# A change to a kernel

A Trainium2 kernel in Tile. Each change is traced through the code before it is run; then its result is given, and at the end why.

## The inputs

From the reference program:

~~~python
D_MODEL = 2048
BATCH = 1
SEQ = 512
DEPTH = 1
HEAD_DIM = 64
D_MIX = D_MODEL
SWA_HEADS = D_MIX // (2 * HEAD_DIM)
SWA_KV_HEADS = SWA_HEADS // 4
SB_HEADS = D_MIX // (2 * HEAD_DIM)
GQA_GROUP = SWA_HEADS // SWA_KV_HEADS
WINDOW = 128
BLOCK = 128
N_BUCKETS = 32
MAX_DISTANCE = 128
D_FF = 4 * D_MODEL
EPS = 1e-6
SWA_Q_W = SWA_HEADS * HEAD_DIM
SWA_KV_W = SWA_KV_HEADS * HEAD_DIM
SB_W = SB_HEADS * HEAD_DIM
D_IN = SWA_Q_W + 2 * SWA_KV_W + 3 * SB_W
D_CAT = SWA_Q_W + SB_W
kernel_name = "hymba_swa_sink_stickbreaking_sqrelu"
_drawn_inputs = setup_inputs
def setup_inputs(seed: int = 0) -> dict:
    key = jax.random.key(seed)
    ks = jax.random.split(key, 13)
    f32 = jnp.float32
    x = jax.random.normal(ks[0], (BATCH, SEQ, D_MODEL), f32)
    norm_attn_g = 1.0 + 0.02 * jax.random.normal(ks[1], (DEPTH, D_MODEL), f32)
    w_in = jax.random.normal(ks[2], (DEPTH, D_MODEL, D_IN), f32) * D_MODEL ** -0.5
    q_norm_g = 1.0 + 0.02 * jax.random.normal(ks[3], (DEPTH, HEAD_DIM), f32)
    k_norm_g = 1.0 + 0.02 * jax.random.normal(ks[4], (DEPTH, HEAD_DIM), f32)
    sinks = 0.5 * jax.random.normal(ks[5], (DEPTH, SWA_HEADS), f32)
    rel_bias = 0.5 * jax.random.normal(ks[6], (N_BUCKETS, SWA_HEADS), f32)
    swa_out_g = 1.0 + 0.02 * jax.random.normal(ks[7], (DEPTH, SWA_Q_W), f32)
    sb_out_g = 1.0 + 0.02 * jax.random.normal(ks[8], (DEPTH, SB_W), f32)
    w_out = jax.random.normal(ks[9], (DEPTH, D_CAT, D_MODEL), f32) * D_CAT ** -0.5
    norm_mlp_g = 1.0 + 0.02 * jax.random.normal(ks[10], (DEPTH, D_MODEL), f32)
    w_up = jax.random.normal(ks[11], (DEPTH, D_MODEL, D_FF), f32) * D_MODEL ** -0.5
    w_down = jax.random.normal(ks[12], (DEPTH, D_FF, D_MODEL), f32) * D_FF ** -0.5
    return {"x": x, "norm_attn_g": norm_attn_g, "w_in": w_in, "q_norm_g": q_norm_g,
            "k_norm_g": k_norm_g, "sinks": sinks, "rel_bias": rel_bias,
            "swa_out_g": swa_out_g, "sb_out_g": sb_out_g, "w_out": w_out,
            "norm_mlp_g": norm_mlp_g, "w_up": w_up, "w_down": w_down}
def setup_inputs(seed=0):
    import zlib
    import numpy as np
    out = dict(_drawn_inputs(seed))
    spreads = {}
    factors = {'q_norm_g': 4.68,
     'k_norm_g': 5.938,
     'sinks': 31.144,
     'swa_out_g': 76.833,
     'sb_out_g': 80.678,
     'norm_mlp_g': 14.3}
    for name, (base, spread) in spreads.items():
        noise = np.random.default_rng([zlib.crc32(name.encode()), seed]).standard_normal(out[name].shape)
        drawn = base * np.exp(spread * noise) if base else spread * noise
        out[name] = __import__('jax').numpy.asarray(drawn.astype(out[name].dtype))
    for name, factor in factors.items():
        out[name] = (out[name] * factor).astype(out[name].dtype)
    return out
~~~

## The kernel

This version passes the check below. Parts that the changes do not touch are left out, as marked.

~~~python
import math
from collections import deque
from contextlib import ExitStack
from functools import partial
import numpy as np
import concourse.bass as bass
import concourse.tile as tile
from concourse import mybir
from concourse._compat import with_exitstack
F32 = mybir.dt.float32
F32R = mybir.dt.float32r
AF = mybir.ActivationFunctionType
ALU = mybir.AluOpType
AX = mybir.AxisListType
PSUM = bass.MemoryType.PSUM
DRAM = bass.MemoryType.DRAM
P = 128
T = 512
NT = T // P
D = 2048
KD = D // P
DFF = 8192
DH = 64
NH = 16
NB = 32
QW, KVW, SBW = 1024, 256, 1024
O1, O2, O3, O4, O5 = QW, QW + KVW, QW + 2 * KVW, QW + 2 * KVW + SBW, QW + 2 * KVW + 2 * SBW
EPS = 1e-6
NEG = -1.0e30
RV = 384
LAG = 11
CHAIN = 3
LN_SCALE = 2.0 ** -44
def bias_select():
    max_exact = NB // 2
    d = np.arange(P)
    ratio = np.maximum(d, 1).astype(np.float32) / max_exact
    large = max_exact + (np.log(ratio) / math.log(128 / max_exact) * (NB - max_exact)).astype(np.int32)
    bucket = np.where(d < max_exact, d, np.minimum(large, NB - 1))
    e = np.zeros((NB + 1, RV), np.float32)
    for i in range(RV):
        dist = 255 - i
        if 0 <= dist < P:
            e[bucket[dist], i] = 1.0
        else:
            e[NB, i] = NEG
    return e
@with_exitstack
def hymba_layer(ctx: ExitStack, tc: tile.TileContext, x, norm_attn_g, w_in, q_norm_g, k_norm_g,
# ... lines 50 to 54 left out
    const = ctx.enter_context(tc.tile_pool(name="const", bufs=1))
    dram = ctx.enter_context(tc.tile_pool(name="dram", bufs=1, space=DRAM))
    wst = ctx.enter_context(tc.tile_pool(name="wst", bufs=4))
    whl = ctx.enter_context(tc.tile_pool(name="whl", bufs=4))
    sm = ctx.enter_context(tc.tile_pool(name="sm", bufs=4))
    pp = ctx.enter_context(tc.tile_pool(name="pp", bufs=4, space=PSUM))
    pa = ctx.enter_context(tc.tile_pool(name="pa", bufs=4, space=PSUM))
    odd, even, attn = ExitStack(), ExitStack(), ExitStack()
    big = {1: odd.enter_context(tc.tile_pool(name="big1", bufs=KD // 2)),
           0: even.enter_context(tc.tile_pool(name="big0", bufs=KD // 2))}
    edge = ctx.enter_context(tc.tile_pool(name="edge", bufs=1, side="right"))
    edge.tile([P, 120], F32, name="pad_right")
    once = attn.enter_context(tc.tile_pool(name="once", bufs=1, side="right"))
    qkp = attn.enter_context(tc.tile_pool(name="qkp", bufs=7, side="right"))
    vp = attn.enter_context(tc.tile_pool(name="vp", bufs=8, side="right"))
    wtp = attn.enter_context(tc.tile_pool(name="wtp", bufs=2, side="right"))
    wk = attn.enter_context(tc.tile_pool(name="wk", bufs=2, side="right"))
    def bank(name):
        return pa.tile([P, 512], F32, tag="pa", name=name)
    def split(st, hi, lo):
        cast = nc.scalar.copy(out=hi, in_=st)
        nc.vector.tensor_tensor(out=lo, in0=st, in1=hi.bitcast(F32), op=ALU.subtract)
        return cast
    def wchunk(load, name, perm=None):
        st = wst.tile([P, 2, 512], F32, tag="st", name=f"st_{name}")
        load(st)
        hi = whl.tile([P, 2, 512], F32R, tag="hi", name=f"hi_{name}")
        lo = whl.tile([P, 2, 512], F32R, tag="lo", name=f"lo_{name}")
        if perm is None:
            split(st, hi, lo)
        else:
# ... lines 86 to 90 left out
        return hi, lo
    last_in = [None]
    def cols(w, c0):
        v = w.rearrange("(k p) c -> p k c", p=P)
        def load(st, c):
            last_in[0] = nc.sync.dma_start(out=st, in_=v[:, 2 * c:2 * c + 2, c0:c0 + 512])
        return lambda c: partial(load, c=c)
    def mm3(ps, a, b, first, last):
        (ah, al), (bh, bl) = a, b
        nc.tensor.matmul(ps, ah, bh, start=first, stop=False)
        nc.tensor.matmul(ps, ah, bl, start=False, stop=False)
        nc.tensor.matmul(ps, al, bh, start=False, stop=last)
    ident = const.tile([P, P], F32, name="ident")
    nc.scalar.dma_start(out=ident, in_=eye)
    NG = 50
    gT = const.tile([P, NG], F32, name="gT")
    gin = wk.tile([16, P], F32, tag="wb", name="gin")
    nc.scalar.dma_start(out=gin, in_=norm_attn_g.rearrange("o (k p) -> (o k) p", p=P))
    xv = x.rearrange("(t p) c -> p t c", p=P)
    ss1 = const.tile([P, NT, 4], F32, name="ss1")
    hT = []
    kv_src = cols(w_in, O1)
    def xblock(n):
        xb = wtp.tile([P, NT, 512], F32, tag="wt", name=f"xb{n}")
        if n == 0:
            nc.sync.dma_start(out=xb[:, :, 0:256], in_=xv[:, :, 0:256])
            kv_parts.append(wchunk(kv_src(0), "kv0"))
            nc.sync.dma_start(out=xb[:, :, 256:512], in_=xv[:, :, 256:512])
        else:
            nc.sync.dma_start(out=xb, in_=xv[:, :, n * 512:(n + 1) * 512])
        return xb
    def xpose(n, xb):
        for kk in range(4):
            k = 4 * n + kk
            tr = bank(f"xt{k}")
            for t in range(NT):
                nc.tensor.transpose(tr[:, t * P:(t + 1) * P], xb[:, t, kk * P:(kk + 1) * P], ident)
            h = big[k % 2].tile([P, 2, T], F32R, tag="big", name=f"hT{k}")
            nc.scalar.mul(out=h[:, 0], in_=tr, mul=gT[:, k:k + 1])
            nc.vector.scalar_tensor_tensor(out=h[:, 1], in0=tr, scalar=gT[:, k:k + 1],
                                           in1=h[:, 0].bitcast(F32), op0=ALU.mult, op1=ALU.subtract)
            hT.append(h)
    def xsquares(n, xb):
        for t in range(NT):
            junk = wk.tile([P, 512], F32, tag="wd", name=f"jx{n}_{t}")
            nc.scalar.activation(out=junk, in_=xb[:, t], func=AF.Square, accum_out=ss1[:, t, n:n + 1])
    kv_parts = []
    gps = bank("gps")
    nc.tensor.transpose(gps[:, 0:16], gin, ident[0:16, 0:16])
    nc.vector.tensor_copy(out=gT[:, 0:16], in_=gps[:, 0:16])
    xbs = [xblock(0)]
    ps_kv = [pp.tile([P, 512], F32, tag="pp", name=f"ps_kv{m}") for m in range(4)]
    def kv_products(n, parts):
        for cc, (hi, lo) in enumerate(parts):
            for m in range(4):
                ms = slice(m * P, (m + 1) * P)
                for kk in range(2):
                    k = 4 * n + 2 * cc + kk
                    mm3(ps_kv[m], (hi[:, kk, ms], lo[:, kk, ms]), (hT[k][:, 0], hT[k][:, 1]), k == 0, k == KD - 1)
    for n in range(4):
        if n:
            kv_parts = [wchunk(kv_src(2 * n), f"kv{2 * n}")]
        if n + 1 < 4:
            xbs.append(xblock(n + 1))
        kv_parts.append(wchunk(kv_src(2 * n + 1), f"kv{2 * n + 1}"))
        xpose(n, xbs[n])
        if n + 1 < 4:
            kv_products(n, kv_parts)
        xsquares(n, xbs[n])
    graw = wk.tile([NG, P], F32, tag="wa", name="graw")
# ... lines 161 to 168 left out
    nc.tensor.transpose(gps2[:, 0:NG], graw, ident[0:NG, 0:NG])
    nc.vector.tensor_copy(out=gT[:, 16:NG], in_=gps2[:, 16:NG])
    nc.vector.tensor_scalar(out=gT[:, 48:49], in0=gT[:, 48:49], scalar1=0.125, scalar2=None, op0=ALU.mult)
    lnb = const.tile([P, 1], F32, name="lnb")
    nc.vector.memset(lnb, 0.5 * math.log(LN_SCALE))
    epsb = const.tile([P, 1], F32, name="epsb")
    nc.vector.memset(epsb, EPS * LN_SCALE)
    c15 = const.tile([P, 1], F32, name="c15")
    nc.vector.memset(c15, 1.5)
    ones2 = const.tile([P, 2], F32, name="ones2")
    nc.vector.memset(ones2, 1.0)
    bo32 = wk.tile([P, P], F32, tag="wb", name="bo32")
    nc.vector.memset(bo32, 0.0)
    for s in range(2):
        nc.vector.memset(bo32[s * DH:(s + 1) * DH, s * DH:(s + 1) * DH], 1.0 / DH)
    bo = const.tile([P, P], F32R, name="bo")
    nc.vector.tensor_copy(out=bo, in_=bo32)
    def rsqrt(ms, y, t1):
        nc.scalar.activation(out=y, in_=ms, func=AF.Ln, scale=LN_SCALE)
        nc.scalar.activation(out=y, in_=y, func=AF.Exp, scale=-0.5, bias=lnb)
        nc.scalar.square(out=t1, in_=y)
        nc.vector.tensor_tensor(out=t1, in0=ms, in1=t1, op=ALU.mult)
        nc.vector.tensor_scalar(out=t1, in0=t1, scalar1=-0.5, scalar2=1.5, op0=ALU.mult, op1=ALU.add)
        nc.vector.tensor_tensor(out=y, in0=y, in1=t1, op=ALU.mult)
    def rnorm(sums, n, r, name):
        ms = sm.tile([P, NT], F32, tag="ms", name=f"ms_{name}")
        t1 = sm.tile([P, NT], F32, tag="t1", name=f"t1_{name}")
        nc.vector.tensor_scalar(out=ms, in0=sums, scalar1=1.0 / n, scalar2=EPS, op0=ALU.mult, op1=ALU.add)
        rsqrt(ms, r, t1)
    def spread(r, dst, name):
        ps = bank(f"sp_{name}")
        for t in range(NT):
            nc.tensor.transpose(ps[:, t * P:(t + 1) * P], r[:, t:t + 1].broadcast_to([P, P]), ident)
        nc.vector.tensor_copy(out=dst, in_=ps)
    r1 = const.tile([P, NT], F32, name="r1")
    r1s = sm.tile([P, NT], F32, tag="rs", name="r1s")
    nc.vector.tensor_reduce(out=r1s, in_=ss1, axis=AX.X, op=ALU.add)
    rnorm(r1s, D, r1, "r1")
    rbc = once.tile([P, T], F32, name="rbc")
    spread(r1, rbc, "r1")
    kv_products(3, kv_parts)
    sel_sb = wk.tile([NB + 1, RV], F32, tag="wc", name="sel_sb")
    nc.scalar.dma_start(out=sel_sb, in_=sel)
    rb = const.tile([NB + 1, NH], F32, name="rb")
    nc.vector.memset(rb, 1.0)
    nc.scalar.dma_start(out=rb[0:NB], in_=rel_bias)
    sink = const.tile([P, NH], F32, name="sink")
# ... lines 216 to 218 left out
    rv = wk.tile([NH, RV], F32, tag="we", name="rv")
    nc.vector.tensor_copy(out=rv, in_=bps[0:NH, 0:RV])
    skew = dram.tile([NH, P, RV], F32, name="skew")
    nc.scalar.dma_start(out=skew, in_=rv.rearrange("h (o i) -> h o i", o=1).broadcast_to([NH, P, RV]))
    def bias_ap(h):
        a = skew[h]
        return bass.AP(tensor=a.tensor, offset=a.offset + P - 1, ap=[[RV - 1, P], [1, 2 * P]])
    chains, units, flight, clock = [], deque(), deque(), [0]
    def enqueue(pair_units):
        for u in pair_units:
            units.append((clock[0] + LAG, u))
    def pump():
        clock[0] += 1
        chains[:] = [g for g in chains if next(g, None) is not None]
        if clock[0] % 2:
            begun = bool(units) and units[0][0] <= clock[0]
            if begun:
                begin, end = units.popleft()[1]
                begin()
                flight.append(end)
            flight.append(None) if not begun and flight else None
        elif len(flight) > 1:
            end = flight.popleft()
            if flight[0] is None:
                flight.clear()
            end()
    def drain():
        while units or flight:
            pump()
    def group_T(src, name, evac, perm=None, after=None):
        ps, done = [pp.tile([P, 512], F32, tag="pp", name=f"ps_{name}{m}") for m in range(4)], []
        for c in range(KD // 2):
            hi, lo = wchunk(src(c), f"{name}{c}", perm)
            for m in range(4):
                ms = slice(m * P, (m + 1) * P)
                for kk in range(2):
                    k = 2 * c + kk
                    mm3(ps[m], (hi[:, kk, ms], lo[:, kk, ms]), (hT[k][:, 0], hT[k][:, 1]),
                        k == 0, k == KD - 1)
                if c == KD // 2 - 1:
                    done.append(evac(m, ps[m]))
                if m % 2:
                    pump()
# ... lines 262 to 264 left out
    def hilo(src, o):
        nc.scalar.copy(out=o[:, 0], in_=src)
        nc.gpsimd.tensor_tensor(out=o[:, 1], in0=src, in1=o[:, 0].bitcast(F32), op=ALU.subtract)
    def evacuated(ps, by, name):
        f = wk.tile([P, T], F32, tag="nf", bufs=4, name=f"f_{name}")
        nc.vector.scalar_tensor_tensor(out=f, in0=ps, scalar=by, in1=rbc, op0=ALU.mult, op1=ALU.mult)
        return f
    def normed(ps, gcol, name):
        qf = evacuated(ps, 1.0, name)
        o = qkp.tile([P, 2, T], F32R, tag="qk", name=f"hl_{name}")
        def chain():
            sq = wk.tile([P, T], F32, tag="wb", name=f"sq_{name}")
            nc.scalar.square(out=sq, in_=qf)
            sh = wk.tile([P, T], F32R, tag="wc", name=f"sh_{name}")
            nc.scalar.copy(out=sh, in_=sq)
            sl = wk.tile([P, T], F32R, tag="wd", name=f"sl_{name}")
            nc.vector.tensor_tensor(out=sl, in0=sq, in1=sh.bitcast(F32), op=ALU.subtract)
            for _ in range(CHAIN):
                yield True
            mp = bank(f"mp_{name}")
            nc.tensor.matmul(mp, bo, sh, start=True, stop=False)
            nc.tensor.matmul(mp, bo, sl, start=False, stop=True)
            y = wk.tile([P, T], F32, tag="wc", name=f"y_{name}")
            t1 = wk.tile([P, T], F32, tag="wd", name=f"qt_{name}")
            nc.scalar.activation(out=y, in_=mp, func=AF.Ln, scale=LN_SCALE, bias=epsb)
            nc.scalar.activation(out=y, in_=y, func=AF.Exp, scale=-0.5, bias=lnb)
            nc.scalar.square(out=t1, in_=y)
            nc.vector.scalar_tensor_tensor(out=t1, in0=mp, scalar=EPS, in1=t1, op0=ALU.add, op1=ALU.mult)
            nc.scalar.activation(out=t1, in_=t1, func=AF.Identity, scale=-0.5, bias=c15)
            nc.vector.scalar_tensor_tensor(out=qf, in0=qf, scalar=gT[:, gcol:gcol + 1], in1=y,
                                           op0=ALU.mult, op1=ALU.mult)
            nc.vector.tensor_tensor(out=qf, in0=qf, in1=t1, op=ALU.mult)
            hilo(qf, o)
        g = chain()
        next(g)
        chains.append(g)
        return o
    def scaled(ps, by, name):
        f = evacuated(ps, by, name)
        o = qkp.tile([P, 2, T], F32R, tag="qk", name=f"hl_{name}")
        hilo(f, o)
        return o
    oscr = dram.tile([2 * 8, P, T], F32, name="oscr")
    const.tile([P, 24], F32, name="pad_left")
    sm.tile([P, 32], F32, tag="pad", bufs=1, name="pad_small")
    S = [once.tile([P, T], F32, name=f"S{b}") for b in range(2)]
    def finish_o(av, branch, c, keep=False):
        if c == 0:
            nc.scalar.square(out=S[branch], in_=av)
        else:
            sq = wk.tile([P, T], F32, tag="we", name=f"osq{branch}_{c}")
            nc.scalar.square(out=sq, in_=av)
            nc.gpsimd.tensor_tensor(out=S[branch], in0=S[branch], in1=sq, op=ALU.add)
        if keep:
            return parts(av, branch, c)
        o = wk.tile([P, T], F32, tag="we", name=f"o{branch}_{c}")
        nc.scalar.copy(out=o, in_=av)
        nc.sync.dma_start(out=oscr[8 * branch + c], in_=o)
        return None
    def parts(src, branch, c):
        g = gT[:, 32 + 8 * branch + c:33 + 8 * branch + c]
        o = big[branch].tile([P, 2, T], F32R, tag="big", name=f"ohl{branch}_{c}")
        nc.scalar.mul(out=o[:, 0], in_=src, mul=g)
        nc.vector.scalar_tensor_tensor(out=o[:, 1], in0=src, scalar=g, in1=o[:, 0].bitcast(F32),
                                       op0=ALU.mult, op1=ALU.subtract)
        return o
    def fetch(branch, c):
        f = wk.tile([P, T], F32, tag="we", name=f"of{branch}_{c}")
        nc.sync.dma_start(out=f, in_=oscr[8 * branch + c])
        return parts(f, branch, c)
    def kv_evac(m, ps):
        if m < 2:
            return normed(ps, 49, f"k{m}")
        return evacuated(ps, 1.0, f"v{m}")
    kT0, kT1, vf0, vf1 = [kv_evac(m, ps_kv[m]) for m in range(4)]
    kT = [kT0, kT1]
    va = [vp.tile([P, KVW], F32, tag="v", name=f"va{t}") for t in range(NT)]
    def va_turn():
        yield True
        for t in range(NT):
            tr = bank(f"vt{t}")
            for m, f in enumerate((vf0, vf1)):
                nc.tensor.transpose(tr[:, m * P:(m + 1) * P], f[:, t * P:(t + 1) * P], ident)
            nc.vector.tensor_copy(out=va[t], in_=tr[:, 0:KVW])
    chains.append(va_turn())
    def swa_pair(g, m, q, turned):
        c = 4 * g + m
        k = kT[g]
        heads = (8 * g + m, 8 * g + m + 4)
        bias = []
        def load_bias():
            bias.append(wk.tile([P, 2, 2 * P], F32, tag="bias", bufs=4, name=f"bias{c}"))
            with tc.issue_after(last_in[0].ins):
                for s in range(2):
                    nc.sync.dma_start(out=bias[0][:, s], in_=bias_ap(heads[s]))
        prs_of = {}
        def scores(hf):
            sc = [bank(f"sc{c}_{hf}{s}") for s in range(2)]
            for nn in range(2):
                n = 2 * hf + nn
                k0 = max(n - 1, 0) * P
                o0 = nn * 256 if n else P
                for a, b in ((0, 0), (0, 1), (1, 0)):
                    for s in range(2):
                        rows = slice(s * DH, (s + 1) * DH)
                        nc.tensor.matmul(sc[s][:, o0:o0 + 256], q[rows, a, n * P:(n + 1) * P],
                                         k[rows, b, k0:k0 + 256],
                                         start=(a == 0 and b == 0), stop=(a == 1))
            return sc
        def softmax(hf, sc):
            prs = []
            bt = bias[0]
            for s in range(2):
                h = heads[s]
                pr = wk.tile([P, 2, 256], F32, tag=("wa", "wb")[s], name=f"pr{c}_{hf}{s}")
                scv = sc[s].rearrange("p (n k) -> p n k", n=2)
                if hf == 0:
                    nc.gpsimd.memset(pr[:, 0, 0:P], NEG)
                    nc.vector.tensor_tensor(out=pr[:, 0, P:], in0=scv[:, 0, P:], in1=bt[:, s, P:], op=ALU.add)
                    nc.vector.tensor_tensor(out=pr[:, 1], in0=scv[:, 1], in1=bt[:, s], op=ALU.add)
                else:
                    nc.vector.tensor_tensor(out=pr, in0=scv,
                                            in1=bt[:, s:s + 1].broadcast_to([P, 2, 256]), op=ALU.add)
                mx = sm.tile([P, 2], F32, tag="mx", name=f"mx{c}_{hf}{s}")
                nc.vector.tensor_reduce(out=mx, in_=pr, axis=AX.X, op=ALU.max)
                nm = sm.tile([P, 2], F32, tag="nm", name=f"nm{c}_{hf}{s}")
                nc.vector.tensor_scalar(out=nm, in0=mx, scalar1=sink[:, h:h + 1], scalar2=-1.0,
                                        op0=ALU.max, op1=ALU.mult)
                den = sm.tile([P, 2], F32, tag="den", name=f"den{c}_{hf}{s}")
                es = sm.tile([P, 2], F32, tag="es", name=f"es{c}_{hf}{s}")
                for nn in range(2):
                    nc.scalar.activation(out=pr[:, nn], in_=pr[:, nn], func=AF.Exp, bias=nm[:, nn:nn + 1],
                                         accum_out=den[:, nn:nn + 1])
                nc.scalar.activation(out=es, in_=nm, func=AF.Exp, bias=sink[:, h:h + 1])
                nc.vector.tensor_tensor(out=den, in0=den, in1=es, op=ALU.add)
                nc.vector.reciprocal(out=den, in_=den)
                for nn in range(2):
                    nc.gpsimd.tensor_scalar(out=pr[:, nn], in0=pr[:, nn], scalar1=den[:, nn:nn + 1],
                                            scalar2=1.0, op0=ALU.mult, op1=ALU.mult)
                prs.append(pr)
            return prs
        def turn(hf, prs):
            b0 = 1 if hf == 0 else 0
            f0 = 0 if hf == 0 else 3 * P
            for s in range(2):
                tr = bank(f"ptr{c}_{hf}{s}")
                prf = prs[s].rearrange("p n k -> p (n k)")
                for b in range(b0, 4):
                    nc.tensor.transpose(tr[:, b * P:(b + 1) * P], prf[:, b * P:(b + 1) * P], ident)
                nc.vector.tensor_copy(out=turned[m][:, s, f0:f0 + (4 - b0) * P], in_=tr[:, b0 * P:])
        def begin(hf):
            if hf == 0:
                load_bias()
            prs_of[hf] = softmax(hf, scores(hf))
        def end(hf):
            if hf == 0:
                turned[m] = wtp.tile([P, 2, 7 * P], F32, tag="wt", name=f"pt{c}")
            turn(hf, prs_of.pop(hf))
            if hf == 0 or m % 2 == 0:
                return
            for s in range(2):
                kv = slice((2 * g + s) * DH, (2 * g + s + 1) * DH)
                av = bank(f"av{c}_{s}")
                for j in (0, 2, 1, 3):
                    n = min(256, T - j * P)
                    for r in range(2):
                        nc.tensor.matmul(av[r * DH:(r + 1) * DH, j * P:j * P + n], va[j][:, kv],
                                         turned[m - 1 + r][:, s, j * 256:j * 256 + n],
                                         start=(j == 0), stop=(j == 3))
                finish_o(av, 0, 4 * g + 2 * s + m // 2)
        return [(partial(begin, hf), partial(end, hf)) for hf in range(2)]
    qperm = (lambda st: st.rearrange("p (s m d) -> p m s d", s=2, m=4, d=DH),
             lambda st: st.rearrange("p (m s d) -> p m s d", s=2, m=4, d=DH))
    for g in range(2):
        qs = group_T(cols(w_in, 512 * g), f"qa{g}_", lambda m, ps, g=g: normed(ps, 48, f"q{g}{m}"), perm=qperm)
        turned = {}
        for m in range(4):
            enqueue(swa_pair(g, m, qs[m], turned))
    def v_group(o):
        ps = [pp.tile([P, 512], F32, tag="pp", name=f"ps_v{o}{t}") for t in range(NT)]
        src = cols(w_in, O5 + 512 * o)
        vs = []
        for c in range(KD // 2):
            hi, lo = wchunk(src(c), f"v{o}_{c}")
            for t in range(NT):
# ... lines 450 to 453 left out
                if c == KD // 2 - 1:
                    v = vp.tile([P, 512], F32, tag="v", name=f"v{o}_{t}")
                    nc.scalar.mul(out=v, in_=ps[t], mul=r1[:, t:t + 1])
                    vs.append(v)
                if t % 2:
                    pump()
        return vs
    def sb_pair(c, q, k, vs, keep):
        wt, ws_of = [], {}
        def scores(i):
            wn = max((i + 1) * P, 256)
            sc = [bank(f"z{c}_{i}{s}") for s in range(2)]
            for a, b in ((0, 0), (0, 1), (1, 0)):
                for s in range(2):
                    rows = slice(s * DH, (s + 1) * DH)
                    nc.tensor.matmul(sc[s][:, 0:wn], q[rows, a, i * P:(i + 1) * P], k[rows, b, 0:wn],
                                     start=(a == 0 and b == 0), stop=(a == 1))
            return sc
        def weights(i, sc):
            w = (i + 1) * P
            dg = slice(i * P, (i + 1) * P)
            ws = []
            for s in range(2):
                z = sc[s][:, 0:w]
                a = wk.tile([P, 512], F32, tag=("wa", "wc")[s], name=f"a{c}_{i}{s}")[:, 0:w]
                b = wk.tile([P, 512], F32, tag=("wb", "wd")[s], name=f"b{c}_{i}{s}")[:, 0:w]
                nc.scalar.copy(out=b, in_=z)
                nc.scalar.activation(out=a, in_=z, func=AF.Abs)
                nc.scalar.activation(out=a, in_=a, func=AF.Exp, scale=-1.0)
                nc.scalar.activation(out=a, in_=a, func=AF.Ln, bias=1.0)
                nc.vector.scalar_tensor_tensor(out=a, in0=z, scalar=0.0, in1=a, op0=ALU.max, op1=ALU.add)
                nc.gpsimd.affine_select(out=a[:, dg], in_=a[:, dg], pattern=[[-1, P]], compare_op=ALU.is_gt,
                                        fill=0.0, base=0, channel_multiplier=1)
                nc.vector.tensor_tensor_scan(out=a[:, ::-1], data0=ones2[:, 0:1].broadcast_to([P, w]),
                                             data1=a[:, ::-1], initial=0.0, op0=ALU.mult, op1=ALU.add)
                nc.vector.tensor_tensor(out=b, in0=b, in1=a, op=ALU.subtract)
                nc.gpsimd.affine_select(out=b[:, dg], in_=b[:, dg], pattern=[[-1, P]], compare_op=ALU.is_gt,
                                        fill=NEG, base=0, channel_multiplier=1)
                nc.scalar.activation(out=b, in_=b, func=AF.Exp)
                ws.append(b)
            return ws
        def turn(i, ws):
            w = (i + 1) * P
            for s in range(2):
                tr = bank(f"wtr{c}_{i}{s}")
                for j in range(i + 1):
                    nc.tensor.transpose(tr[:, j * P:(j + 1) * P], ws[s][:, j * P:(j + 1) * P], ident)
                nc.vector.tensor_copy(out=wt[s][:, 0:i + 1, i * P:w],
                                      in_=tr[:, 0:w].rearrange("p (j q) -> p j q", q=P))
        def begin(i):
            ws_of[i] = weights(i, scores(i))
        def end(i):
            if i == 0:
                wt.extend(wtp.tile([P, 4, 512], F32, tag="wt", name=f"wt{c}_{s}") for s in range(2))
            turn(i, ws_of.pop(i))
            if i < 3:
                return
            av = bank(f"bv{c}")
            cc = c % 4
            for j in range(4):
                for s in range(2):
                    nc.tensor.matmul(av[s * DH:(s + 1) * DH, j * P:],
                                     vs[j][:, (2 * cc + s) * DH:(2 * cc + s + 1) * DH],
                                     wt[s][:, j, j * P:], start=(j == 0), stop=(j == 3))
            o = finish_o(av, 1, c, keep)
            if o is not None:
                ohl[1, c] = o
        return [(partial(begin, i), partial(end, i)) for i in range(4)]
    ohl = {}
    def fetch_a(c):
        if c:
            ohl[0, c - 1] = fetch(0, c - 1)
    qkv = w_in[:, O3:O5].rearrange("(k p) (s c) -> p k s c", p=P, s=2)
    for o in range(2):
        vs = v_group(o)
        for hq in range(2):
            qd = 2 * o + hq
            def src(c, qd=qd):
                def load(st):
                    for kk in range(2):
                        nc.sync.dma_start(out=st[:, kk].rearrange("p (s c) -> p s c", s=2),
                                          in_=qkv[:, 2 * c + kk, :, qd * 256:(qd + 1) * 256])
                return load
            q0, q1, k0, k1 = group_T(src, f"qk{qd}_",
                                     lambda m, ps, qd=qd: scaled(ps, 0.125 if m < 2 else 1.0, f"b{qd}{m}"),
                                     after=fetch_a if qd == 3 else None)
            for pr, (q, k) in enumerate(((q0, k0), (q1, k1))):
                c = 2 * qd + pr
                enqueue(sb_pair(c, q, k, vs, keep=(qd == 3)))
    def branch_scale(b):
        ps = bank(f"rs{b}")
        for t in range(NT):
            nc.tensor.matmul(ps[:, 2 * t:2 * t + 2], S[b][:, t * P:(t + 1) * P], ones2, start=True, stop=True)
        r = const.tile([P, NT], F32, name=f"rb{b}")
        rnorm(ps[:, 0:2 * NT].rearrange("p (t o) -> p t o", o=2)[:, :, 0], QW, r, f"b{b}")
        return r
    wo = w_out.rearrange("(k p) n -> p k n", p=P)
    ascr = dram.tile([4, P, NT, 512], F32, name="ascr")
    def out_group(b, n, evac, ahead=None, between=None, within=None):
        ps = [pp.tile([P, 512], F32, tag="pp", name=f"ps_o{b}{n}{t}") for t in range(NT)]
        for c2 in range(4):
            def load(st, c2=c2):
                nc.sync.dma_start(out=st, in_=wo[:, 8 * b + 2 * c2:8 * b + 2 * c2 + 2, n * 512:(n + 1) * 512])
            hi, lo = wchunk(load, f"o{b}{n}{c2}")
            if ahead:
                ahead(c2)
            for t in range(NT):
                ts = slice(t * P, (t + 1) * P)
# ... lines 562 to 567 left out
                if t % 2:
                    pump()
                if within and (c2, t) == (1, 1):
                    within()
            if between and c2 in (1, 2):
                between(c2 - 1)
    def fetch_two(b):
        def ahead(c2):
            for c in (2 * c2, 2 * c2 + 1):
                if (b, c) not in ohl:
                    ohl[b, c] = fetch(b, c)
        return ahead
    rs, xs_of = {}, {}
    def evac_a(n, t, ps):
        xs = xs_of.pop(t)
        nc.vector.scalar_tensor_tensor(out=xs, in0=ps, scalar=rs[0][:, t:t + 1], in1=xs, op0=ALU.mult, op1=ALU.add)
        nc.sync.dma_start(out=ascr[n, :, t], in_=xs)
    def ahead_a(n, fetching):
        def ahead(c2):
            if fetching:
                fetching(c2)
            if c2 == 2:
                for t in range(NT):
                    xs_of[t] = wk.tile([P, 512], F32, tag="bias", bufs=4, name=f"xs{n}{t}")
                    nc.sync.dma_start(out=xs_of[t], in_=xv[:, t, n * 512:(n + 1) * 512])
        return ahead
    def scale_a():
        rs[0] = branch_scale(0)
    for n in range(4):
        out_group(0, n, evac_a, within=scale_a if n == 0 else None, ahead=ahead_a(n, fetch_two(0) if n == 0 else fetch_two(1) if n == 3 else None))
    drain()
    even.close()
    HP = T // 2
    KP = KD // 2
    G = DFF // 256
    x2scr = dram.tile([4, P, NT, 512], F32, name="x2scr")
    ss2 = const.tile([P, NT, 4], F32, name="ss2")
    rp = const.tile([P, NT], F32, name="rp")
# ... lines 606 to 609 left out
    def begin_b(c2):
        if c2 == 1:
            rs[1] = branch_scale(1)
            attn.close()
            for k in range(6):
                hp[k] = mlp.enter_context(tc.tile_pool(name=f"h2_{k}", bufs=1, side="right"))
            pools["sp"] = mlp.enter_context(tc.tile_pool(name="sp", bufs=2, side="right"))
            pools["xw"] = tail.enter_context(tc.tile_pool(name="xw", bufs=4, side="right"))
    h2 = {}
    xts = {}
    def evac_b(n, t, ps):
        xt = pools["xw"].tile([P, 512], F32, tag="xt", name=f"x2_{n}{t}")
# ... lines 622 to 624 left out
        xs = pools["xw"].tile([P, 512], F32, tag="xs", bufs=5, name=f"xs2_{n}{t}")
        nc.scalar.activation(out=xs, in_=xt, func=AF.Square, accum_out=ss2[:, t, n:n + 1])
        xts[n, t] = xt, xs
        if n == 0:
            if t < NT - 1:
                return
            ms = sm.tile([P, NT], F32, tag="ms", name="ms_rp")
# ... lines 632 to 639 left out
    def turn_x2(n, kk, banks):
        k = 2 * n + kk
        hq = (pools["aba"] if k == KP - 1 else pools["xw"]).tile([P, 8, HP], F32, tag="a" if k == KP - 1 else "hq",
                                                                 bufs=1, name=f"hq{k}")
        trs, gains = [], [gT[:, 16 + 2 * k + r:17 + 2 * k + r] for r in range(2)]
        for r in range(2):
            tr = banks.tile([P, 512], F32, tag="pa" if banks is pa else "pp", name=f"x2t{k}{r}")
            c0 = (2 * kk + r) * P
            for t in range(NT):
                nc.tensor.transpose(tr[:, t * P:(t + 1) * P], xts[n, t][:, c0:c0 + P], ident)
            trs.append(tr.rearrange("p (b t) -> p b t", b=2))
            nc.scalar.mul(out=hq[:, 1:3] if r else hq[:, 0::7], in_=trs[r], mul=gains[r])
        hi = hp[k].tile([P, 7, HP], F32R, name=f"h2h{k}", tag=f"h{k}")
        lo = hp[k].tile([P, 7, HP], F32R, name=f"h2l{k}", tag=f"l{k}")
# ... lines 654 to 658 left out
    wu = w_up.rearrange("(k p) c -> p k c", p=P)
    raws, sums, parts_u, last_sum = {}, {}, {}, [None]
    def u_load(i):
        if i < G * KP // 2:
            g, c = divmod(i, KP // 2)
            st = wst.tile([P, 4, 256], F32, tag="st", name=f"st_u{i}")
            nc.sync.dma_start(out=st, in_=wu[:, 4 * c:4 * c + 4, g * 256:(g + 1) * 256])
            raws[i] = st.rearrange("p (a k) (r c) -> p a (k r) c", a=2, r=2)
    def u_sums(i):
        if i < G * KP // 2:
            w = raws[i]
            s_ = pools["sp"].tile([P, 2, 4, P], F32, tag="s", name=f"s_u{i}")
            for o, a, b, op in ((s_[:, :, 0], w[:, :, 0], w[:, :, 2], ALU.add),
                                (s_[:, :, 2], w[:, :, 1], w[:, :, 0], ALU.subtract),
                                (s_[:, :, 1], s_[:, :, 0], w[:, :, 1], ALU.subtract),
                                (s_[:, :, 3], w[:, :, 3], s_[:, :, 1], ALU.subtract)):
                last_sum[0] = nc.gpsimd.tensor_tensor(out=o, in0=a, in1=b, op=op)
            sums[i] = s_
    def u_split(i):
        if i < G * KP:
            w = raws[i // 2][:, i % 2]
            hi = whl.tile([P, 7, P], F32R, tag="hi", name=f"hi_u{i}")
            lo = whl.tile([P, 7, P], F32R, tag="lo", name=f"lo_u{i}")
            parts_u[i] = hi, lo
            s_ = sums[i // 2][:, i % 2]
            split(w[:, 1:4], hi[:, 0:3], lo[:, 0:3])
            split(s_, hi[:, 3:7], lo[:, 3:7])
    U_PRODUCTS = ((0, 0, 0, 0), (2, 1, 1, 0), (1, 6, 3, 1), (3, 3, 2, 0), (5, 5, 2, 1), (4, 4, 1, 1), (6, 2, 3, 0))
    def u_products(i, ps):
        g, k = divmod(i, KP)
        (wh, wl), (hh, hl) = parts_u.pop(i), h2[k]
        begun = set()
        for a, b, n, half in U_PRODUCTS:
            o = ps[n][:, half * HP:(half + 1) * HP]
            first = k == 0 and n not in begun
            begun.add(n)
            nc.tensor.matmul(o, wh[:, a], hh[:, b], start=first, stop=False, skip_group_check=True)
            nc.tensor.matmul(o, wh[:, a], hl[:, b], start=False, stop=False, skip_group_check=True)
            nc.tensor.matmul(o, wl[:, a], hh[:, b], start=False, stop=(k == KP - 1), skip_group_check=True)
    ac = [dram.tile([7, P, 2, 4, HP], F32, name=f"ac{c}") for c in range(G // 4)]
    def u_finish(g, ps, ew):
        w, x_, y, z = [b.rearrange("p (h t) -> p h t", h=2) for b in ps]
        p1 = ew.tile([P, HP], F32, tag="p1", name=f"p1_{g}")
        e = ew.tile([P, 5, HP], F32, tag="e", name=f"e{g}")
        u = ew.tile([P, 2, HP], F32, tag="u", name=f"u{g}")
# ... lines 704 to 724 left out
        ah = ew.tile([P, 7, HP], F32R, tag="ah", name=f"ah{g}")
        al = ew.tile([P, 7, HP], F32R, tag="al", name=f"al{g}")
# ... lines 727 to 736 left out
    def u_step(i, ps, finishing):
        if i % 2 == 0:
            u_load(i // 2 + 4)
            u_sums(i // 2 + 2)
        u_split(i + 2)
        u_products(i, ps)
        if finishing is not None:
            next(finishing, None)
    def u_begin(c2):
        if c2 == 3:
            for i in range(4):
                u_load(i)
            u_sums(0)
            u_split(0)
            u_sums(1)
    for n in range(4):
        out_group(1, n, evac_b, ahead={0: begin_b, 3: u_begin}.get(n),
                  between=None if n == 0 else lambda kk, n=n: turn_x2(n - 1, kk, pa))
    u_split(1)
    odd.close()
    rwa = ctx.enter_context(tc.tile_pool(name="rwa", bufs=2))
    aba = pools["aba"] = ctx.enter_context(tc.tile_pool(name="aba", bufs=1))
    hp[6] = hp[7] = ctx.enter_context(tc.tile_pool(name="h67", bufs=1))
    def u_banks(g):
        pool, tag = ((pa, "pa"), (pp, "pp"))[g % 2]
        return [pool.tile([P, 512], F32, tag=tag, name=f"ps_u{g}{m}") for m in range(4)]
    ps = u_banks(0)
    for i in range(KP):
        if i in (1, 2):
            turn_x2(3, i - 1, pp)
        u_step(i, ps, None)
    q2 = const.tile([P, NT], F32, name="q2")
    t2 = const.tile([P, NT], F32, name="t2")
    nc.vector.tensor_reduce(out=q2, in_=ss2, axis=AX.X, op=ALU.add)
    nc.vector.tensor_scalar(out=t2, in0=q2, scalar1=1.0 / D, scalar2=EPS, op0=ALU.mult, op1=ALU.add)
    for _ in range(2):
# ... lines 773 to 776 left out
    ew = left.enter_context(tc.tile_pool(name="ew", bufs=1))
    NC = G // 4
    wd = w_down.rearrange("(g r p) n -> r p g n", r=2, p=P)
    raw, tsum, act, parts_d = {}, {}, {}, {}
    last_cast = [None]
    def d_products(cj):
        if cj:
            return (("P1", 0, "B11", 0, False), ("P5", 3, "T1", 2, False), ("P7", 5, "T3", 3, False),
                    ("P6", 4, "T2", 1, False), ("P2", 1, "B21", 0, True), ("P3", 6, "B22", 2, True),
                    ("P4", 2, "T4", 3, True))
        return (("P1", 0, "B11", 0, False), ("P3", 6, "B22", 1, False), ("P2", 1, "B21", 0, True),
                ("P5", 3, "T1", 2, False), ("P7", 5, "T3", 3, False), ("P6", 4, "T2", 1, False),
                ("P4", 2, "T4", 3, True))
    ORDER = [p[1] for p in d_products(1)]
    def d_load(cj, r):
        if cj < 2 * NC:
            c, j = divmod(cj, 2)
            for h in range(2):
                pool = rwa if (4 * cj + 2 * r + h) % 6 < 2 else rwb
                st = pool.tile([P, 2, 1024], F32, tag="rw", name=f"st_d{cj}{r}{h}")
                nc.sync.dma_start(out=st, in_=wd[1 - r, :, 4 * c + 2 * h:4 * c + 2 * h + 2,
                                                 j * 1024:(j + 1) * 1024])
                for n in range(2):
                    raw[cj, f"B{r + 1}{n + 1}", h] = st[:, :, n * 512:(n + 1) * 512]
    def d_act(c, i):
        if c < NC:
            if (c, i) not in act:
                act[c, i] = (aba if i == ORDER[0] else abb).tile([P, 2, 4, HP], F32R, tag="a", name=f"ad{c}{i}")
            nc.sync.dma_start(out=act[c, i].bitcast(F32), in_=ac[c][i])
    def d_sum(cj, name):
        if cj < 2 * NC:
            a, b = {"T1": ("B12", "B11"), "T2": ("B22", "T1"), "T3": ("B22", "B12"), "T4": ("B21", "T2")}[name]
            for h in range(2):
                pool, tag = (t3, "t3") if name == "T3" else (wst, "st")
                o = pool.tile([P, 2, 512], F32, tag=tag, name=f"{name}_{cj}{h}")
                nc.gpsimd.tensor_tensor(out=o, in0=raw[cj, a, h], in1=raw[cj, b, h], op=ALU.subtract)
                raw[cj, name, h] = o
    def d_split(q):
        if q < 14 * NC and (q, 0) not in parts_d:
            cj, s = divmod(q, 7)
            for h in range(2):
                hi = whl.tile([P, 2, 512], F32R, tag="hi", name=f"hi_d{q}{h}")
                lo = whl.tile([P, 2, 512], F32R, tag="lo", name=f"lo_d{q}{h}")
                last_cast[0] = split(raw[cj, d_products(cj)[s][2], h], hi, lo)
                parts_d[q, h] = hi, lo
    def d_take(q, banks):
        cj, s = divmod(q, 7)
        c, j = divmod(cj, 2)
        name, _, _, b, _ = d_products(cj)[s]
        last = c == NC - 1
        def column(n, tt, i):
            return 2 * j + n, 2 * i + tt
        def done(o, n, t):
            nc.sync.dma_start(out=out[t * P:(t + 1) * P, n * 512:(n + 1) * 512], in_=o)
        def onto(o, n, t):
            xt = x2p.tile([P, 512], F32, tag="x2", name=f"x2r{n}{t}")
            nc.sync.dma_start(out=xt, in_=x2scr[n, :, t])
            nc.vector.scalar_tensor_tensor(out=o, in0=xt, scalar=t2[:, t:t + 1], in1=o, op0=ALU.mult, op1=ALU.add)
        target = {"P1": "U2", "P6": "U2", "P5": "C22", "P7": "C22", "P2": "C11", "P3": "C12", "P4": "C21"}[name]
        n_, i_ = {"U2": (0, 0), "C22": (1, 1), "C11": (0, 0), "C12": (1, 0), "C21": (0, 1)}[target]
        for tt in range(2):
            o, ps = sums_d[target, j, tt], banks[b][tt]
            n, t = column(n_, tt, i_)
            if c == 0 and name not in ("P7", "P6"):
                nc.scalar.copy(out=o, in_=ps)
                if cj == 0 and name == "P5":
                    o = sums_d["C12", 0, tt]
                    nc.vector.tensor_tensor(out=o, in0=o, in1=ps, op=ALU.add)
            elif last and (name == "P2" or j and name in ("P3", "P4")):
                nc.vector.scalar_tensor_tensor(out=o, in0=ps, scalar=q2[:, t:t + 1], in1=o,
                                               op0=ALU.mult, op1=ALU.add)
# ... lines 848 to 854 left out
        for tt in range(2):
            if name == "P1":
                o = sums_d["C11", j, tt]
                nc.scalar.mul(out=o, in_=o, mul=q2[:, tt:tt + 1])
            if name == "P6" and j:
                d_last("C21", 1, tt, nc.gpsimd)
        if name == "P6" and j:
            for target in ("C12", "C22"):
                for tt in range(2):
                    d_last(target, 1, tt, nc.gpsimd, last_cast[0])
    def d_last(target, j, tt, by, behind=None):
        n_, i_ = {"C22": (1, 1), "C12": (1, 0), "C21": (0, 1)}[target]
        o, n, t = sums_d[target, j, tt], 2 * j + n_, 2 * i_ + tt
        by.tensor_tensor(out=o, in0=o, in1=sums_d["U2", j, tt], op=ALU.add)
        with tc.issue_after(behind.ins) if behind is not None else ExitStack():
            nc.scalar.mul(out=o, in_=o, mul=q2[:, t:t + 1])
        if not j or target == "C22":
            nc.sync.dma_start(out=out[t * P:(t + 1) * P, n * 512:(n + 1) * 512], in_=o)
    for g in range(1, G):
        finishing = u_finish(g - 1, ps, ew)
        ps = u_banks(g)
        for k in range(KP):
            if g == G - 1:
                if k == 1:
                    d_load(0, 0)
                    d_act(0, ORDER[0])
                elif k == 6:
                    d_split(0)
            u_step(g * KP + k, ps, finishing)
    finishing = u_finish(G - 1, ps, ew)
    mlp.close()
    rwb = ctx.enter_context(tc.tile_pool(name="rwb", bufs=4, side="right", reuse_waits="tile"))
    t3 = ctx.enter_context(tc.tile_pool(name="t3", bufs=2, side="right", reuse_waits="tile"))
    abb = ctx.enter_context(tc.tile_pool(name="abb", bufs=6, side="right", reuse_waits="tile"))
    sums_d = {}
    acc0 = [hp[6].tile([P, 3, 512], F32, tag=tag, name=f"acc_{tag}") for tag in ("h6", "l6", "h7", "l7")]
    for i, n in enumerate(("U2", "C12", "C22", "C11", "C21")):
        for tt in range(2):
            sums_d[n, 0, tt] = acc0[(2 * i + tt) // 3][:, (2 * i + tt) % 3]
    before = None
    for cj in range(2 * NC):
        c, j = divmod(cj, 2)
        if cj == 0:
            d_load(0, 1)
            for i in ORDER[1:]:
                act[0, i] = abb.tile([P, 2, 4, HP], F32R, tag="a", name=f"ad0{i}")
# ... lines 901 to 903 left out
        for s, (name, ai, _, b, more) in enumerate(d_products(cj)):
            q = 7 * cj + s
            late = cj == 0
            if cj == 0 and s == 0:
                with tc.issue_after(last_sum[0].ins):
                    d_sum(cj, "T1")
            if s == 0:
                d_load(cj + 1, 0)
            if s == late:
                d_sum(cj, "T3")
            elif s == 1 + late:
                d_sum(cj, "T2")
            elif s == 3 + late:
                d_sum(cj, "T4")
            elif s == 5:
                d_sum(cj + 1, "T1")
            if s == 2:
                d_load(cj + 1, 1)
            if j == 1 and s:
                d_act(c + 1, ORDER[s - 1])
            elif j == 0 and c and s == 0:
                d_act(c, ORDER[6])
            d_split(q + 1)
            if cj == 2 * NC - 1 and s == 4:
                d_split(q + 2)
            if before is not None:
                d_take(*before)
            if cj == 2 * NC - 1 and s >= 5:
                for target in (("C22", "C12"), ("C21",))[s - 5]:
                    for tt in range(2):
                        d_last(target, 0, tt, nc.vector)
            if q < 2:
                for _ in range((4, 3)[q]):
                    next(finishing, None)
            if not more:
                pool, tag = ((pa, "pa"), (pp, "pp"))[b // 2]
                banks[b] = [pool.tile([P, 512], F32, tag=tag, name=f"ps_d{q}{tt}") for tt in range(2)]
            a = act[c, ai]
            at_end = q == 14 * NC - 1
            for h, tt in sorted(((h, tt) for h in range(2) for tt in range(2)), key=lambda x: x[::-1] if at_end else x):
# ... lines 944 to 946 left out
                for kk in range(2):
                    al, ar = a[:, 0, 2 * h + kk, ts], a[:, 1, 2 * h + kk, ts]
                    first, end = h == 0 and kk == 0 and not more, h == 1 and kk == 1
                    nc.tensor.matmul(o, al, bh[:, kk], start=first, stop=False, skip_group_check=True)
                    nc.tensor.matmul(o, al, bl[:, kk], start=False, stop=False, skip_group_check=True)
                    nc.tensor.matmul(o, ar, bh[:, kk], start=False, stop=end, skip_group_check=True)
            before = q, banks
            if q == 2:
# ... lines 955 to 957 left out
                acc = ctx.enter_context(tc.tile_pool(name="acc", bufs=1, reuse_waits="tile"))
                x2p = ctx.enter_context(tc.tile_pool(name="x2p", bufs=4, reuse_waits="tile"))
                sums_d |= {(n, 1, tt): acc.tile([P, 512], F32, name=f"{n}_1{tt}")
                           for n in ("U2", "C22", "C11", "C12", "C21") for tt in range(2)}
    d_take(*before)
_INS = ['x', 'norm_attn_g', 'w_in', 'q_norm_g', 'k_norm_g', 'sinks', 'rel_bias', 'swa_out_g', 'sb_out_g',
        'w_out', 'norm_mlp_g', 'w_up', 'w_down']
def kernel(**inputs):
# ... lines 966 to 972 left out
    for name, a in given.items():
        arrays[f"in_{name}"] = a
        args.append(nc.dram_tensor(f"in_{name}", a.shape, mybir.dt.from_np(a.dtype), kind="ExternalInput").ap())
    args.append(nc.dram_tensor("out_0", (1, T, D), F32, kind="ExternalOutput").ap())
# ... lines 977 to 981 left out
~~~

## The check

Each version is built for the chip and then run in the instruction-level simulator with its race detector on. The run must end, and the outputs must be finite and agree with the reference within bounds. A version can fail by a data race, a semaphore race, a deadlock, NaN or inf, wrong values, a read of memory that it has not written, or a refusal by the build. The simulator fills memory that was never written with NaN and refuses most reads of bytes that still belong to an earlier tile. Tile gives a tile its slot at its first write; tiles of one tag take their slots in the order in which the code first writes them, while other ready work may be reordered; a deadlock over slots is found when the kernel is built.

## Change 1, to the kernel above

~~~diff
--- before.py
+++ after.py
@@ -104,7 +104,7 @@
     nc.scalar.dma_start(out=ident, in_=eye)
     NG = 50
     gT = const.tile([P, NG], F32, name="gT")
-    gin = wk.tile([16, P], F32, tag="wb", name="gin")
+    gin = wk.tile([16, P], F32, tag="wb", bufs=3, name="gin")
     nc.scalar.dma_start(out=gin, in_=norm_attn_g.rearrange("o (k p) -> (o k) p", p=P))
     xv = x.rearrange("(t p) c -> p t c", p=P)
     ss1 = const.tile([P, NT, 4], F32, name="ss1")
@@ -132,7 +132,7 @@
             hT.append(h)
     def xsquares(n, xb):
         for t in range(NT):
-            junk = wk.tile([P, 512], F32, tag="wd", name=f"jx{n}_{t}")
+            junk = wk.tile([P, 512], F32, tag="wd", bufs=3, name=f"jx{n}_{t}")
             nc.scalar.activation(out=junk, in_=xb[:, t], func=AF.Square, accum_out=ss1[:, t, n:n + 1])
     kv_parts = []
     gps = bank("gps")
@@ -177,7 +177,7 @@
     nc.vector.memset(c15, 1.5)
     ones2 = const.tile([P, 2], F32, name="ones2")
     nc.vector.memset(ones2, 1.0)
-    bo32 = wk.tile([P, P], F32, tag="wb", name="bo32")
+    bo32 = wk.tile([P, P], F32, tag="wb", bufs=3, name="bo32")
     nc.vector.memset(bo32, 0.0)
     for s in range(2):
         nc.vector.memset(bo32[s * DH:(s + 1) * DH, s * DH:(s + 1) * DH], 1.0 / DH)
@@ -233,15 +233,16 @@
         if clock[0] % 2:
             begun = bool(units) and units[0][0] <= clock[0]
             if begun:
-                begin, end = units.popleft()[1]
+                begin, end, ahead = units.popleft()[1]
                 begin()
-                flight.append(end)
+                flight.append((ahead, end))
             flight.append(None) if not begun and flight else None
-        elif len(flight) > 1:
+        elif flight and len(flight) > (flight[0] or (0,))[0]:
             end = flight.popleft()
-            if flight[0] is None:
+            if flight and all(f is None for f in flight):
                 flight.clear()
-            end()
+            if end:
+                end[1]()
     def drain():
         while units or flight:
             pump()
@@ -273,11 +274,11 @@
         qf = evacuated(ps, 1.0, name)
         o = qkp.tile([P, 2, T], F32R, tag="qk", name=f"hl_{name}")
         def chain():
-            sq = wk.tile([P, T], F32, tag="wb", name=f"sq_{name}")
+            sq = wk.tile([P, T], F32, tag="wb", bufs=3, name=f"sq_{name}")
             nc.scalar.square(out=sq, in_=qf)
             sh = wk.tile([P, T], F32R, tag="wc", name=f"sh_{name}")
             nc.scalar.copy(out=sh, in_=sq)
-            sl = wk.tile([P, T], F32R, tag="wd", name=f"sl_{name}")
+            sl = wk.tile([P, T], F32R, tag="wd", bufs=3, name=f"sl_{name}")
             nc.vector.tensor_tensor(out=sl, in0=sq, in1=sh.bitcast(F32), op=ALU.subtract)
             for _ in range(CHAIN):
                 yield True
@@ -285,7 +286,7 @@
             nc.tensor.matmul(mp, bo, sh, start=True, stop=False)
             nc.tensor.matmul(mp, bo, sl, start=False, stop=True)
             y = wk.tile([P, T], F32, tag="wc", name=f"y_{name}")
-            t1 = wk.tile([P, T], F32, tag="wd", name=f"qt_{name}")
+            t1 = wk.tile([P, T], F32, tag="wd", bufs=3, name=f"qt_{name}")
             nc.scalar.activation(out=y, in_=mp, func=AF.Ln, scale=LN_SCALE, bias=epsb)
             nc.scalar.activation(out=y, in_=y, func=AF.Exp, scale=-0.5, bias=lnb)
             nc.scalar.square(out=t1, in_=y)
@@ -376,7 +377,7 @@
             bt = bias[0]
             for s in range(2):
                 h = heads[s]
-                pr = wk.tile([P, 2, 256], F32, tag=("wa", "wb")[s], name=f"pr{c}_{hf}{s}")
+                pr = wk.tile([P, 2, 256], F32, tag=("wa", "wb")[s], bufs=2 + s, name=f"pr{c}_{hf}{s}")
                 scv = sc[s].rearrange("p (n k) -> p n k", n=2)
                 if hf == 0:
                     nc.gpsimd.memset(pr[:, 0, 0:P], NEG)
@@ -432,7 +433,7 @@
                                          turned[m - 1 + r][:, s, j * 256:j * 256 + n],
                                          start=(j == 0), stop=(j == 3))
                 finish_o(av, 0, 4 * g + 2 * s + m // 2)
-        return [(partial(begin, hf), partial(end, hf)) for hf in range(2)]
+        return [(partial(begin, hf), partial(end, hf), 1) for hf in range(2)]
     qperm = (lambda st: st.rearrange("p (s m d) -> p m s d", s=2, m=4, d=DH),
              lambda st: st.rearrange("p (m s d) -> p m s d", s=2, m=4, d=DH))
     for g in range(2):
@@ -476,7 +477,7 @@
             for s in range(2):
                 z = sc[s][:, 0:w]
                 a = wk.tile([P, 512], F32, tag=("wa", "wc")[s], name=f"a{c}_{i}{s}")[:, 0:w]
-                b = wk.tile([P, 512], F32, tag=("wb", "wd")[s], name=f"b{c}_{i}{s}")[:, 0:w]
+                b = wk.tile([P, 512], F32, tag=("wb", "wd")[s], bufs=3, name=f"b{c}_{i}{s}")[:, 0:w]
                 nc.scalar.copy(out=b, in_=z)
                 nc.scalar.activation(out=a, in_=z, func=AF.Abs)
                 nc.scalar.activation(out=a, in_=a, func=AF.Exp, scale=-1.0)
@@ -518,7 +519,7 @@
             o = finish_o(av, 1, c, keep)
             if o is not None:
                 ohl[1, c] = o
-        return [(partial(begin, i), partial(end, i)) for i in range(4)]
+        return [(partial(begin, i), partial(end, i), 2) for i in range(4)]
     ohl = {}
     def fetch_a(c):
         if c:
~~~

### Trace

1. Hunks in order.
 - `gin`, `bo32`, `sq`, `pr` for s=1 and `b` for s=0: tag `wb` goes from 2 to 3 slots.
 - `junk`, `sl`, `qt` (`t1`) and `b` for s=1: tag `wd` goes from 2 to 3 slots.
 - `pr` takes `bufs=2 + s`, which is `wa` 2 and `wb` 3.
 - `pump`: units become triples, `flight` holds `(ahead, end)` or None, and the retire test becomes `len(flight) > (flight[0] or (0,))[0]`. The clear needs all entries None, and `end[1]()` is called under `if end`.
 - `swa_pair` returns ahead 1; `sb_pair` returns ahead 2.
 - No PSUM tag, shape or engine operand changes.

2. Do all users of a tag agree? Printed `wb` users are `gin`, `bo32`, `sq`, `pr` s=1 and `b` s=0; all say 3. Printed `wd` users are `junk`, `sl`, `qt` and `b` s=1; all say 3. `wa` keeps the default 2 (`graw`, `a`), and `2 + 0` equals it. Lines 161-168 and 216-218 are left out and not guessed at.

3. Space. Growth is 2 × 2048 = 4096 B per partition.
 - Left in the attention phase: const about 1984, `wst` 4×4096 = 16384, `whl` 8×4096 = 32768, `sm` about 1024, `big0` and `big1` 65536. Sum 117696.
 - Right: `edge` 480, `once` 3×2048 = 6144, `qkp` 7×4096 = 28672, `vp` 16384, `wtp` 2×8192 = 16384, `wk` 5 tags × 4096 + `bias` 8192 + `nf` 8192 = 36864. Sum 104928.
 - Total before about 222600, after about 226700. Active memory is 224 KiB = 229376, so about 2700 B remain.
 - The Trainium skill gives about 208 KiB usable once a 16 KiB descriptor scratch for software-generated DMA is taken. The earlier total already exceeds 212992, so that carveout cannot apply to this build. All printed DMAs are issued from `nc.sync` and `nc.scalar`.
 - The down-projection phase supports a high limit: const, `sm`, `wst`, `whl` 52160, `rwa` 16384, `aba` 8192, `h67` 28672, `acc` 20480, `x2p` 8192, and on the right 480 + 32768 + 8192 + 49152. That is 224672, if the left-out lines close `ew`. The new peak is 2048 above it and below 229376. The exact limit is not printed, so a residual risk of refusal stays.
 - `wk` is closed by `attn.close()`, so later phases do not grow.

4. `pump` types. `begin, end, ahead = units.popleft()[1]` unpacks the triple; both `return` lists give triples. `end[1]()` is the partial. A None head gives `(0,)[0] = 0`, so it is popped, and `if end` skips it. An empty `flight` after a pop is safe because `if flight and all(...)` tests first.

5. Clock by hand. `group_T` and `v_group` pump 16 times each by their printed lines. Enqueue clocks: qa0 16, qa1 32, qk0 64, qk1 80, qk2 112, qk3 128. With `LAG` 11 the begins fall on odd clocks: 27..41, 43..57, 75..89, 91..105, 123..137, 139..153. Eight units fill each run, so no backlog arises and begins keep their former clocks.

6. First trips for SWA. Clock 27: [u0]. 28: 1 > 1 is false. 29: [u0,u1]. 30: pop u0. The last begins at 57; 58 pops u6; 59 appends None; 60 pops u7, and [None] is cleared. This equals the earlier behaviour.

7. SB trips. 75: [b0]. 77: [b0,b1], and 78 does not pop, as 2 > 2 is false. 79: [b0,b1,b2]. 80 pops b0. In the middle each odd clock raises the length to 3 and the next even clock retires one. After 105: 106 pops unit 5, 108 pops 6, 110 pops 7, and [None,None] is cleared. No stale None meets the run at 123.

8. Can a fourth `b` wait on a transpose not yet written? Live `b` tiles per tag reach three between an odd and an even clock. `begin(k+3)` is written after `end(k)`, whose `turn` holds the last reads, `nc.tensor.transpose(... ws[s] ...)`. Three slots therefore suffice in code order. With the former two slots this would have been a cycle; the `bufs=3` on `b` closes it. The `a` tiles die inside `weights` at the subtract, so `wa` and `wc` at 2 remain enough.

9. PSUM. Scores take two `pa` banks and release them in the same `begin`; `turn` takes two and releases them at its copy. The order sc0, sc1, sc2, tr0, sc3 always has each bank's reader written earlier. Holding weights longer keeps SBUF only, not a bank.

10. `qkp` has 7 slots and four new tiles come at each evacuation. The last may wait for scores of a pair still to begin. Begin clocks are unchanged. What those scores need, banks freed by prior `weights` and `turn`, comes earlier in code, so the later `end` adds no cycle.

11. `wtp`: `wt.extend` at `end(0)` follows `end(3)` of the previous pair, since ends stay in queue order. `vp`: the `v1` tiles take the slots of `va`, whose last reader is the SWA end at clock 60. `v0` stays until `end(3)` of c=3 at clock 110 and is not displaced.

12. Is a delayed output fetched too early? `fetch_two(1)` at n = 3 tests `if (b, c) not in ohl`. A late `end` for c=7 would make it fetch `oscr[15]`, which `keep` never writes. The last unit begins at 153: 154 pops unit 5, 155 appends None, 156 pops unit 6, 157 appends None, 158 pops unit 7 and sets `ohl[1, 7]`. `out_group` pumps 8 times per group, so n = 3, c2 = 3 starts after 128 + 24 + 6 = 158 pumps. `ahead(3)` for c = 6, 7 thus runs just after that end: `ohl[1, 7]` exists, with no pump to spare. c = 6 ends at 150.

13. Earlier fetches: c = 5 begins its last unit at 137 and ends at 142, ahead of the request at 156; `oscr` is written before it is read, and Tile orders the DRAM tile by its access history. `big1` receives eight `ohl` tiles in eight slots after the odd `hT`, so their changed order reuses none of them.

14. `S[1]` is read by `branch_scale(1)` only in `begin_b`, after `drain()`. At 158 the remaining Nones are cleared, so `drain` ends and `attn.close()` meets no pending unit. The wider `wb`/`wd` only relaxes the norm chains, whose `wc` stays at 2.

15. Weighing. No race, missing write or cycle follows from the printed lines. The riskiest access is the `ohl[1, 7]` lookup, closed by `end[1]()` at clock 158 before `ahead(3)`. The remaining doubt is the space limit. The forecast is a pass.

Verdict before the run: it passes the check (chance of passing: 83 in 100).

### Result

The version passed the check. It also gave the right result on a Trainium2 chip.

## Why change 1 passed

A near version deadlocked:

~~~text
DeadlockException: Deadlock detected!
Tile bias5_2222 (needed by I-2223, InstDMACopy from kernel.py::360) is waiting for a slot of tag 'bias' of pool 'wk' (bufs=4); all of that tag's slots are held by bias1_1370, bias2_1626, bias3_1832, bias4_2010.
Tile pr1_10_1526 (needed by I-1527, InstTensorTensor from kernel.py::387) is waiting for a slot of tag 'wb' of pool 'wk' (bufs=3); all of that tag's slots are held by pr0_10_1290, pr1_00_1387, sq_q13_1445.
Tile sl_q13_1449 (needed by I-1450, InstTensorTensor from kernel.py::282) is waiting for a slot of tag 'wd' of pool 'wk' (bufs=3); all of that tag's slots are held by pr0_11_1305, pr1_01_1404, sl_q12_1434.
[cut]
~~~

From that version to this one:

~~~diff
--- before.py
+++ after.py
@@ -31,5 +31,4 @@
 LAG = 11
 CHAIN = 3
-DEEP = 2
 LN_SCALE = 2.0 ** -44
 def bias_select():
@@ -235,13 +234,14 @@
             begun = bool(units) and units[0][0] <= clock[0]
             if begun:
-                begin, end = units.popleft()[1]
+                begin, end, ahead = units.popleft()[1]
                 begin()
-                flight.append(end)
+                flight.append((ahead, end))
             flight.append(None) if not begun and flight else None
-        elif len(flight) > DEEP:
+        elif flight and len(flight) > (flight[0] or (0,))[0]:
             end = flight.popleft()
-            if flight[0] is None:
+            if flight and all(f is None for f in flight):
                 flight.clear()
-            end()
+            if end:
+                end[1]()
     def drain():
         while units or flight:
@@ -378,5 +378,5 @@
             for s in range(2):
                 h = heads[s]
-                pr = wk.tile([P, 2, 256], F32, tag=("wb", "wd")[s], bufs=3, name=f"pr{c}_{hf}{s}")
+                pr = wk.tile([P, 2, 256], F32, tag=("wa", "wb")[s], bufs=2 + s, name=f"pr{c}_{hf}{s}")
                 scv = sc[s].rearrange("p (n k) -> p n k", n=2)
                 if hf == 0:
@@ -434,5 +434,5 @@
                                          start=(j == 0), stop=(j == 3))
                 finish_o(av, 0, 4 * g + 2 * s + m // 2)
-        return [(partial(begin, hf), partial(end, hf)) for hf in range(2)]
+        return [(partial(begin, hf), partial(end, hf), 1) for hf in range(2)]
     qperm = (lambda st: st.rearrange("p (s m d) -> p m s d", s=2, m=4, d=DH),
              lambda st: st.rearrange("p (m s d) -> p m s d", s=2, m=4, d=DH))
@@ -520,5 +520,5 @@
             if o is not None:
                 ohl[1, c] = o
-        return [(partial(begin, i), partial(end, i)) for i in range(4)]
+        return [(partial(begin, i), partial(end, i), 2) for i in range(4)]
     ohl = {}
     def fetch_a(c):
~~~

The riskiest point is the overlap of SWA units with the `normed` chains, which share `wb` with `pr`. Group 0 begins at odd clocks from 27, and `sq_q13` and `sl_q13` are written just before clock 32. The return of `swa_pair` with ahead 1 retires u1 at 32, before u3 begins at 33. So `pr` needs at most two `wb` slots, leaving one for `sq`. The tags `("wa", "wb")[s]` keep `pr` out of `wd`, so `sl` and `qt` compete only with each other.

The near version held every unit two deep (`DEEP = 2`) and put `pr` in `wb` and `wd`. There u1 ends at 34. At 33, `pr1_10` finds `wb` held by `pr0_10`, `pr1_00` and `sq_q13`. `sq_q13` is freed only after `sl_q13`, which waits on `wd`, held by `pr0_11`, `pr1_01` and `sl_q12`. The mp matmul that frees `sl_q12` and the turn that frees `pr0_11` are written at 34, after u3's begin. Likely they lack a `pa` bank: `mp_q10`, `mp_q11` and u3's two scores hold all four; that part of the message is cut. `bias5` looks like a consequence. The rule comes from the account under The check and from the message: tiles of a tag are first written in code order, and every slot's last reader must be able to run.

For SB, depth 2 is covered by three slots of `b`; `scaled` writes no `sq`.

The trace in hindsight. One sentence above does not hold: step 8's "With the former two slots this would have been a cycle". With two slots `begin(k+2)` would wait for the `turn` of unit k, but its scores hold only two of the four `pa` banks, and by step 9's order the readers of the other two are written earlier, so that `turn` could still run; the third slot lets the units overlap. The verdict does not rest on that sentence. Step 6 decided it, with ahead 1 retiring SWA units as before, and step 8 closed depth 2 for SB. The trace did not count `pr` beside `sq` in `wb`, the mixture on which the near version deadlocked; step 14 passed over it with "only relaxes the norm chains". Step 3's total recounts to 226656 bytes, 2720 under 229376; the result settles its doubt whether the build accepts that, and step 12's fetch with no pump to spare. Steps 5 and 12 take their 16 and 8 pumps from printed lines of functions partly left out; step 3's comparison assumed that unseen lines close `ew`, and without saying so also `tail`, which holds `xw`.

To carry over. When a software pipeline is deepened, count per shared tag the tiles held by all units in flight plus those of interleaved chains, at the clock where a new unit begins before an old one ends. Here depth 2 fitted SB, while SWA beside the norm chains passed at depth 1; depth 2 for SWA with the new tags of `pr` was not run.
